# Modulated block: RWKV-style mixing, top-k sparse attention, product-key expert lookup

A Trainium2 kernel in Tile, and a series of changes to it. Each change is traced through the code, then its result is given.

`run` prepares constants and modulation rows, then takes group s (one 128-token tile) and group p (two tiles) through `front_h`, `rwkv`, `dsa`, `mix` and `peer_select`, and at the end calls `peer_sparse` for every tile. The tensor engine multiplies streamed weights into PSUM banks, with the float32 operands of most of these products split into high and low parts beforehand, and the scalar and vector engines evacuate the sums. Most SBUF tiles share four size classes, `c8`, `c4`, `c2` and `c1`, each with a fixed number of slots, while the expert indices `e` and weights `gw` have tags of their own. The residual and the normalised rows go through DRAM tiles to `peer_sparse`, which gathers expert rows by indirect DMA and accumulates them on the vector engine. The framework generates the semaphores from the tile accesses and reuses a slot only after its tile's last access.

## The inputs

The reference program's inputs, by name, type and shape:

~~~text
x_prompt: float32 [1, 256, 1024]
x_sample: float32 [8, 16, 1024]
c_prompt: float32 [1, 1024]
c_sample: float32 [8, 1024]
cache_k: float32 [1, 8, 256, 16, 64]
cache_v: float32 [1, 8, 256, 16, 64]
cache_kidx: float32 [1, 8, 256, 64]
state_wkv: float32 [1, 8, 16, 64, 64]
state_shift: float32 [1, 8, 3360]
w_ada: float32 [1, 1024, 6144]
b_ada: float32 [1, 6144]
norm1_w: float32 [1, 1024]
w_in: float32 [1, 1024, 9064]
b_gate: float32 [1, 2048]
mu_rw: float32 [1, 3360]
w0: float32 [1, 1024]
w_up: float32 [1, 64, 1024]
a0: float32 [1, 1024]
a_up: float32 [1, 64, 1024]
g_up: float32 [1, 160, 1024]
k_k: float32 [1, 1024]
k_a: float32 [1, 1024]
r_k: float32 [1, 16, 64]
lnx_w: float32 [1, 1024]
lnx_b: float32 [1, 1024]
q_norm_w: float32 [1, 64]
k_norm_w: float32 [1, 64]
w_proj_a: float32 [1, 1024, 1024]
w_proj_b: float32 [1, 1024, 1024]
w_out: float32 [1, 1024, 1024]
norm2_w: float32 [1, 1024]
w_pq: float32 [1, 1024, 1024]
peer_keys: float32 [1, 8, 2, 128, 64]
peer_u: float32 [1, 16384, 1024]
peer_v: float32 [1, 16384, 1024]
~~~

## The kernel

This version passes the check below. Parts that the changes do not touch are left out, as marked.

~~~python
import math
from contextlib import ExitStack
import numpy as np
import concourse.bass as bass
import concourse.tile as tile
import concourse.bacc as bacc
from concourse import mybir
from concourse.bass_utils import run_bass_kernel_spmd
F32 = mybir.dt.float32
F32R = mybir.dt.float32r
BF16 = mybir.dt.bfloat16
I32 = mybir.dt.int32
U32 = mybir.dt.uint32
AF = mybir.ActivationFunctionType
OP = mybir.AluOpType
AX = mybir.AxisListType
EPS = 1e-6
GN_EPS = 64e-5
DEC = math.exp(-0.5)
BIG = 1.0e30
MARK = -3.0e38
RW, DSA, GATE = 3360, 3656, 2048
C_WA = 3072
C_Q = RW
C_K = RW + 1024
C_V = RW + 2048
C_QI = RW + 3072
C_KI = RW + 3584
C_G = RW + DSA
# ... lines 30 to 85 left out
CPACK, COFF = const_pack()
def layout(inp):
    f = {k: np.asarray(v) for k, v in inp.items()}
    A = {}
# ... lines 90 to 117 left out
    A["cpack"] = CPACK
    return {k: np.ascontiguousarray(v) for k, v in A.items()}
OUTS = {
    "y": (384, 1024), "wkv_p": (128, 8, 64), "wkv_s": (128, 8, 8, 64), "sh_p": (128, 27), "sh_s": (128, 8, 27),
    "k": (384, 1024), "v": (384, 1024), "ki": (384, 64),
}
class Group:
    def __init__(self, name):
        self.s = name == "s"
        self.n = name
        self.NT = 128 if self.s else 256
        self.T0 = 0 if self.s else 128
        self.tiles = 1 if self.s else 2
        self.nseq = 8 if self.s else 1
        self.Tq = 16 if self.s else 256
        self.UL = 128 if self.s else 64
        self.NU = self.NT // self.UL
class K:
    def __init__(self, ctx, tc, I, O, dbg=None, stop=None):
# ... lines 137 to 139 left out
        P = lambda name, bufs=1, **kw: ctx.enter_context(tc.tile_pool(name=name, bufs=bufs, **kw))
        self.const = P("const")
        self.pool = P("work")
        self.psum = P("psum", space=bass.MemoryType.PSUM)
        self.dram = P("dram", space=bass.MemoryType.DRAM)
        self.uid = 0
    CLS = {"c8": (8300, 6), "c4": (4160, 15), "c2": (2304, 12), "c1": (1104, 7)}
    OWN = ("w", "whi", "wlo")
    def t(self, shape, dt=F32, tag="b4", bufs=1, own=False):
        self.uid += 1
        n = int(np.prod(shape[1:])) * mybir.dt.size(dt)
        if not own and tag not in self.OWN and n > 256:
            for c in ("c1", "c2", "c4", "c8"):
                if n <= self.CLS[c][0]:
                    return self.pool.tile(shape, dt, name=f"{tag}_{self.uid}", tag=c, bufs=self.CLS[c][1])
            raise ValueError((tag, n))
        return self.pool.tile(shape, dt, name=f"{tag}_{self.uid}", tag=tag, bufs=bufs)
    def ps(self, shape, tag="mm", bufs=3, dt=F32):
        self.uid += 1
        return self.psum.tile(shape, dt, name=f"{tag}_{self.uid}", tag=tag, bufs=bufs)
    def dt_(self, shape):
        self.uid += 1
        return self.dram.tile(shape, F32, name=f"d{self.uid}")
    def tap(self, name, ap):
        if name in self.dbg:
            self.nc.sync.dma_start(self.dbg[name], ap)
    def mm(self, out, l, r, start=True, stop=True, tp=None):
        kw = {} if tp is None else dict(tile_position=tp)
        return self.nc.tensor.matmul(out, l, r, start=start, stop=stop, skip_group_check=True, **kw)
    def setup(self):
        nc = self.nc
        cp = self.const.tile([128, CPACK.shape[1]], F32, name="cpack")
        nc.sync.dma_start(cp, self.I["cpack"])
        self.c = {}
        for k, (o, shp) in COFF.items():
            n = int(np.prod(shp))
            ap = cp[:, o:o + n]
            if len(shp) == 2:
# ... lines 178 to 182 left out
        cols = self.const.tile([128, 75], F32, name="cols")
# ... lines 184 to 189 left out
        self.omka = self.const.tile([128, 8], F32, name="omka")
        nc.vector.tensor_scalar(self.omka, self.col["ka"], -1.0, 1.0, op0=OP.mult, op1=OP.add)
        self.eps = self.const.tile([128, 4], F32, name="eps")
        for i, v in enumerate((EPS, 1e-12, GN_EPS, 0.0)):
            nc.vector.memset(self.eps[:, i:i + 1], v)
        self.idb = self.const.tile([128, 128], BF16, name="idb")
        nc.vector.tensor_copy(self.idb, self.ident)
        self.expb = self.const.tile([128, 8, 8, 16], BF16, name="expb")
        nc.vector.tensor_tensor(self.expb, self.c["blk"].unsqueeze(2).unsqueeze(3).to_broadcast([128, 8, 8, 16]),
                                self.c["dtt"].unsqueeze(1).unsqueeze(1).to_broadcast([128, 8, 8, 16]), op=OP.mult)
        rn = self.const.tile([128, 128], F32, name="qkn")
        nc.sync.dma_start(rn, self.I["rows"][:, 5120:5248].to_broadcast([128, 128]))
        self.rt = self.const.tile([128, 3, 2, 4, 32], F32, name="rt")
# ... lines 203 to 211 left out
        self.rt0 = self.const.tile([128, 3, 4, 32], F32, name="rt0")
        for i in range(3):
# ... lines 214 to 216 left out
            nc.vector.tensor_copy(self.rt0[:, i, 3], rope[:, i, 1])
    def wstream(self, w, c0, n, split=True):
        nc = self.nc
        for kk in range(4):
# ... lines 221 to 229 left out
            else:
                for j in range(2):
                    yield kk * 2 + j, wt[:, j, :n], None
    def split(self, src, shape, tag="sp"):
        hi = self.t(shape, F32R, tag=tag + "h")
        lo = self.t(shape, F32R, tag=tag + "l")
        self.nc.scalar.activation(hi, src, AF.Copy)
        self.nc.vector.tensor_tensor(lo, src, hi, op=OP.subtract)
        return hi, lo
    def nat(self, g, w, c0, n, LT, outs=None, tag="mm"):
        hi, lo = LT
        ps = outs or [self.ps([128, 512], tag=tag)[:, :n] for _ in range(g.tiles)]
        for k, whi, wlo in self.wstream(w, c0, n):
            for i in range(g.tiles):
                lh, ll = hi[:, k, i * 128:(i + 1) * 128], lo[:, k, i * 128:(i + 1) * 128]
                self.mm(ps[i], lh, whi, start=(k == 0), stop=False)
                self.mm(ps[i], lh, wlo, start=False, stop=False)
                self.mm(ps[i], ll, whi, start=False, stop=(k == 7))
        return ps
    def tposed(self, g, w, c0, n, hT, LT):
        nch = -(-n // 128)
        per = 512 // g.NT
        tiles = [self.ps([128, per, g.NT]) for _ in range(-(-nch // per))]
        res = [tiles[c // per][:, c % per] for c in range(nch)]
        for k, whi, wlo in self.wstream(w, c0, n, split=not g.s):
            for c in range(nch):
                m = min(128, n - c * 128)
                o = res[c][:m]
                st = k == 0 and c % per == 0
                if g.s:
                    self.mm(o, whi[:, c * 128:c * 128 + m], hT[:, k], start=st, stop=(k == 7))
                else:
                    self.mm(o, whi[:, c * 128:c * 128 + m], LT[0][:, k], start=st, stop=False)
                    self.mm(o, whi[:, c * 128:c * 128 + m], LT[1][:, k], start=False, stop=False)
                    self.mm(o, wlo[:, c * 128:c * 128 + m], LT[0][:, k], start=False, stop=(k == 7))
        return res, tiles
    def mod(self):
        nc = self.nc
        cT = self.t([128, 8, 9], tag="cT")
        nc.sync.dma_start(cT, self.I["cT"])
        sg = self.t([128, 8, 9], tag="cS")
        nc.scalar.activation(sg, cT, AF.Sigmoid)
        nc.vector.tensor_tensor(sg, sg, cT, op=OP.mult)
        st = self.t([128, 8, 18], F32R, tag="cst")
        nc.vector.tensor_copy(st[:, :, 0:9], sg)
        nc.vector.tensor_tensor(st[:, :, 9:18], sg, st[:, :, 0:9], op=OP.subtract)
        self.modd = self.dt_([19, 6144])
        self.modA = {}
        scT = self.const.tile([128, 2, 8, 9], F32, name="scT")
        order = [0, 1, 2, 3, 4, 5, 6, 7, 8, 9, 10, 11]
        for bl in order:
            p = self.ps([128, 512])
            for k, whi, wlo in self.wstream(self.I["w_ada"], bl * 512, 512):
                self.mm(p[:18], st[:, k], whi, start=(k == 0), stop=False)
                self.mm(p[:18], st[:, k], wlo, start=False, stop=(k == 7))
            mr = self.t([32, 512], tag="mr", bufs=2)
            nc.scalar.activation(mr[:18], p[:18], AF.Copy)
            nc.sync.dma_start(mr[18:19], self.I["b_ada"][:, bl * 512:(bl + 1) * 512])
            if bl < 4:
                q = self.ps([128, 4, 9], tag="tr", bufs=2)
                for c in range(4):
                    self.mm(q[:, c], mr[:19, c * 128:(c + 1) * 128], self.c["sel"][:19])
                nc.vector.tensor_copy(scT[:, bl // 2, (bl % 2) * 4:(bl % 2) * 4 + 4], q)
            else:
                nc.sync.dma_start(self.modd[:, bl * 512:(bl + 1) * 512], mr[:19])
        self.h1B = scT[:, 0]
        self.h1A = self.const.tile([128, 8, 9], F32, name="h1A")
        nc.vector.scalar_tensor_tensor(self.h1A, scT[:, 1], 1.0, self.col["n1"].unsqueeze(2).to_broadcast([128, 8, 9]),
                                       op0=OP.add, op1=OP.mult)
# ... lines 299 to 309 left out
    def rstd(self, ss, n, scale, epsi):
        nc = self.nc
        r = self.t([128, n], tag="rs", bufs=4)
        nc.scalar.activation(r, ss, AF.Sqrt, scale=scale, bias=self.eps[:, epsi:epsi + 1])
        nc.vector.reciprocal(r, r)
        return r
    def transpose8(self, src, dst, engine="s"):
        nc = self.nc
        for hb in range(2):
            p = self.ps([128, 4, 128], tag="tr", bufs=2)
            for c in range(4):
                nc.tensor.transpose(p[:, c], src[:, (hb * 4 + c) * 128:(hb * 4 + c + 1) * 128], self.ident)
            if engine == "s":
                nc.scalar.activation(dst[:, hb * 4:hb * 4 + 4], p, AF.Copy)
            else:
                nc.vector.tensor_copy(dst[:, hb * 4:hb * 4 + 4], p)
    def front_h(self, g):
        nc = self.nc
        g.x = []
        hT = self.t([128, 8, g.NT], tag="hT")
        for i in range(g.tiles):
            x = self.t([128, 1024], tag="x")
            nc.sync.dma_start(x, self.I["x"][g.T0 + i * 128:g.T0 + (i + 1) * 128])
            xn = self.t([128, 1024], tag="xn", bufs=2)
            ss = self.t([128, 1], tag="ss", bufs=4)
            nc.scalar.activation(xn, x, AF.Square, accum_out=ss)
            r = self.rstd(ss, 1, 1.0 / 1024, 0)
            nc.vector.tensor_scalar(xn, x, r, None, op0=OP.mult)
            for hb in range(2):
                p = self.ps([128, 4, 128], tag="tr", bufs=2)
                for c in range(4):
                    nc.tensor.transpose(p[:, c], xn[:, (hb * 4 + c) * 128:(hb * 4 + c + 1) * 128], self.ident)
                if g.s:
                    o = hT[:, hb * 4:hb * 4 + 4].rearrange("p c (b t) -> p c b t", t=16)
                    bc = lambda a: a[:, hb * 4:hb * 4 + 4, :8].unsqueeze(3).to_broadcast([128, 4, 8, 16])
                    nc.vector.tensor_tensor(o, p.rearrange("p c (b t) -> p c b t", t=16), bc(self.h1A), op=OP.mult)
                    nc.vector.tensor_tensor(o, o, bc(self.h1B), op=OP.add)
                else:
                    for c in range(4):
                        cc = hb * 4 + c
                        nc.scalar.activation(hT[:, cc, i * 128:(i + 1) * 128], p[:, c], AF.Identity,
                                             scale=self.h1A[:, cc, 8:9], bias=self.h1B[:, cc, 8:9])
        g.hT = hT
        g.LT = self.split(hT, [128, 8, g.NT], tag="hs")
    def shifted(self, g, c0, ch0, n, tag):
        nc = self.nc
        nch = -(-n // 128)
        L = g.Tq + 1
        per = 512 // g.NT
        res, tiles = self.tposed(g, self.I["w_in"], c0, n, g.hT, g.LT)
        pt = self.t([128, 4, g.nseq, L], tag="pt", bufs=1)
        X = self.t([128, 4, g.NT], tag=tag)
        if g.s:
            for c in range(nch):
                nc.vector.tensor_copy(pt[:, c, :, 0], self.shT[:, :, ch0 + c])
        else:
            nc.vector.memset(pt[:, :, :, 0], 0.0)
        full = n // 128
        parts = []
        for b in range(len(tiles)):
            lo, hi = b * per, min((b + 1) * per, full)
            if hi > lo:
                parts.append((128, lo, hi, tiles[b][:, :hi - lo]))
        if full < nch:
            parts.append((n - full * 128, full, nch, tiles[full // per][:, full % per:full % per + 1]))
        for m, lo, hi, ap in parts:
            for c in range(lo, hi):
                nc.scalar.activation(pt[:m, c, :, 1:], ap[:m, c - lo].rearrange("p (b t) -> p b t", t=g.Tq), AF.Copy)
            d = X[:m, lo:hi].rearrange("p c (b t) -> p c b t", t=g.Tq)
            for c in range(lo, hi):
                nc.vector.tensor_tensor(d[:, c - lo], pt[:m, c, :, 0:g.Tq], pt[:m, c, :, 1:L], op=OP.subtract)
                nc.vector.scalar_tensor_tensor(d[:, c - lo], d[:, c - lo], self.col["mu"][:m, ch0 + c:ch0 + c + 1],
                                               pt[:m, c, :, 1:L], op0=OP.mult, op1=OP.add)
                nc.vector.tensor_copy(g.last[:m, :, ch0 + c], pt[:m, c, :, L - 1])
        return X
    def psum4(self, g, tag="mm", bufs=3):
        per = 512 // g.NT
        tiles = [self.ps([128, per, g.NT], tag=tag, bufs=bufs) for _ in range(4 // per)]
        return [(t, j * per) for j, t in enumerate(tiles)], [tiles[c // per][:, c % per] for c in range(4)]
    def rwkv(self, g):
        nc = self.nc
        g.last = self.t([128, g.nseq, 27], tag="last")
        nc.vector.memset(g.last, 0.0)
        if g.s:
            self.shT = self.t([128, 8, 27], tag="shT")
            nc.sync.dma_start(self.shT, self.I["shT"])
        self.wup = self.t([128, 1024], tag="wup")
        nc.sync.dma_start(self.wup, self.I["wup2"])
        self.gup = self.t([128, 1024], tag="gup")
        self.gup2 = self.t([32, 1024], tag="gup2")
        nc.sync.dma_start(self.gup, self.I["gup"][:128])
        nc.sync.dma_start(self.gup2, self.I["gup"][128:160])
        XW = self.shifted(g, C_WA, 24, 288, "XW")
        nc.scalar.activation(XW[0:64, 0], XW[0:64, 0], AF.Tanh)
        nc.scalar.activation(XW[:, 1], XW[:, 1], AF.Sigmoid)
        nc.scalar.activation(XW[:32, 2], XW[:32, 2], AF.Sigmoid)
        g.oaT = self.t([128, 8, g.NT], tag="oaT")
        for hg in range(2):
            self.rwkv_half(g, hg, XW)
        self.nc.sync.dma_start(self.O["sh_s"] if g.s else self.O["sh_p"], g.last if g.s else g.last[:, 0])
    def rwkv_half(self, g, hg, XW):
        nc = self.nc
        NT, UL, NU = g.NT, g.UL, g.NU
        h4 = hg * 4
        V = lambda t: t.rearrange("p c (u l) -> p c u l", l=UL)
        R = lambda tag: self.t([128, 4, NT], tag=tag)
        r = self.shifted(g, hg * 512, h4, 512, "Xr")
        k = self.shifted(g, 1024 + hg * 512, 8 + h4, 512, "Xk")
        v = self.shifted(g, 2048 + hg * 512, 16 + h4, 512, "Xv")
        sig, a = R("sig"), R("ra")
        for (dst, rows, bias) in ((sig, 0, "w0"), (a, 64, "a0")):
            _, pc = self.psum4(g)
            for c in range(4):
                cg = h4 + c
                self.mm(pc[c], self.wup[rows:rows + 64, cg * 128:(cg + 1) * 128], XW[rows:rows + 64, 0])
                nc.scalar.activation(dst[:, c], pc[c], AF.Sigmoid, bias=self.col[bias][:, cg:cg + 1])
        cs = R("cs")
        for c in range(4):
            nc.vector.tensor_tensor_scan(cs[:, c], self.c["scs" if g.s else "scp"], sig[:, c], 0.0, op0=OP.mult, op1=OP.add)
        nc.vector.tensor_tensor(sig, cs, sig, op=OP.subtract)
        nc.scalar.activation(sig, sig, AF.Exp, scale=-DEC)
# ... lines 431 to 449 left out
        AR = self.t([128, 4, NU, 2, UL], tag="AR")
# ... lines 451 to 454 left out
        for c in range(4):
            nc.vector.tensor_scalar(a[:, c], a[:, c], self.col["ka"][:, h4 + c:h4 + c + 1],
                                    self.omka[:, h4 + c:h4 + c + 1], op0=OP.mult, op1=OP.add)
        nc.vector.tensor_tensor(k, k, a, op=OP.mult)
        for c in range(4):
            nc.vector.scalar_tensor_tensor(a[:, c], r[:, c], self.col["rk"][:, h4 + c:h4 + c + 1], k[:, c],
                                           op0=OP.mult, op1=OP.mult)
        nc.vector.tensor_tensor(k, k, Di, op=OP.mult)
        step = 16 if g.s else 64
        DC = self.t([128, 4, 8], tag="DC")
        nu = NT // step
        nc.vector.tensor_copy(DC[:, :, :nu], cs.rearrange("p c (u l) -> p c u l", l=step)[:, :, :, step - 1])
        MBs, MKs = [], []
        mask = self.c["ms" if g.s else "mp"]
        W2 = 2 * UL
        for i in range(g.tiles):
            for src, lst, tg in ((kk, MBs, "MB"), (k, MKs, "MK")):
                M = self.t([128, 8, W2], tag=tg, bufs=1 if g.s else 1)
                Mv = M.rearrange("p (c q) x -> p c q x", q=2)
                lst.append(M)
                nper = 512 // W2
                for par in range(2):
                    pr = slice(64 * par, 64 * par + 64)
                    for c0 in range(0, 4, nper):
                        p = self.ps([128, nper, W2], tag="ax", bufs=3)
# ... lines 480 to 489 left out
    def rwkv_tile(self, g, hg, i, AR, bT, kT, vT, rkk, MB, MK, DC, XW):
        nc = self.nc
        UL, NU = g.UL, g.NU
# ... lines 493 to 495 left out
        for src, tg in ((bT, "bn"), (kT, "kn"), (vT, "vn")):
            o = self.t([128, 512], tag=tg)
            p = self.ps([128, 4, 128], tag="tr", bufs=2)
            for c in range(4):
                nc.tensor.transpose(p[:, c], src[:, c, tok], self.ident)
            nc.scalar.activation(o, p.rearrange("p a b -> p (a b)"), AF.Copy)
            nat.append(o)
        bn, kn, vn = nat
        TT = self.rwkv_inverse(g, MB)
        U = self.t([128, 512], tag="U")
        if g.s:
            self.rwkv_chain_s(g, hg, AR, MB, MK, TT, bn, kn, vn, U, DC)
        else:
            self.rwkv_chain_p(g, hg, i, AR, MB, MK, TT, bn, kn, vn, U, DC)
        y = g.y
        pb = self.ps([128, 8], tag="tr", bufs=2)
        for c in range(4):
            self.mm(pb, rkk[:, c, tok], self.c["ind"][:, c], start=(c == 0), stop=(c == 3))
        bon = self.t([128, 8], tag="bon")
        nc.vector.tensor_copy(bon, pb)
        H = lambda t: t.rearrange("p (h d) -> p h d", d=64)
        B8 = lambda s: s.unsqueeze(2).to_broadcast([128, 8, 64])
        sm = self.t([128, 8], tag="gnm")
        nc.vector.tensor_reduce(out=sm, in_=H(y), op=OP.add, axis=AX.X)
        nc.vector.tensor_scalar(sm, sm, 1.0 / 64, None, op0=OP.mult)
        nc.vector.tensor_tensor(H(y), H(y), B8(sm), op=OP.subtract)
        sq = self.t([128, 512], tag="gsq")
# ... lines 523 to 544 left out
    def rwkv_inverse(self, g, MB):
        nc = self.nc
        UL = g.UL
        sc = self.dt_([128, 8, UL])
        nc.sync.dma_start(sc, MB[:, :, 0:UL])
        NL = self.t([64, 16, 16], tag="NL")
# ... lines 551 to 553 left out
        T = self.t([64, 16, 16], tag="TL")
        X = self.t([64, 16, 16], tag="TX")
# ... lines 556 to 561 left out
        TT = self.t([128, 8, UL], tag="TT")
# ... lines 563 to 565 left out
        for q in range(8):
            c0 = (16 * q) % UL
            nc.sync.dma_start(TT[16 * q:16 * q + 16, :, c0:c0 + 16], sx[q].rearrange("h s t -> s h t"))
        if g.s:
            return TT
        TN = self.t([128, 8, UL], tag="TN")
        pT = self.ps([128, 8, 64], tag="tr", bufs=2)
        for h in range(8):
            for c in range(2):
                rr = slice(64 * c, 64 * c + 64)
                self.mm(pT[rr, h], TT[rr, h], self.ident[rr, rr], tp=(64 * c, 64 * c))
        nc.scalar.activation(TN, pT, AF.Copy)
        for lev, mk in enumerate(("ma", "mb")):
            NO = self.t([128, 8, UL], tag="NO")
            nc.vector.tensor_tensor(NO, MB[:, :, 0:UL], self.c[mk].unsqueeze(1).to_broadcast([128, 8, UL]), op=OP.mult)
            px = self.ps([128, 8, 64], tag="ax", bufs=3)
            for h in range(8):
                for c in range(2):
                    rr = slice(64 * c, 64 * c + 64)
                    self.mm(px[rr, h], NO[rr, h], TN[rr, h], tp=(64 * c, 64 * c))
            X2 = self.t([128, 8, UL], tag="NX")
            nc.scalar.activation(X2, px, AF.Copy)
# ... lines 588 to 601 left out
    def rwkv_chain_p(self, g, hg, i, AR, MB, MK, TT, bn, kn, vn, U, DC):
# ... lines 603 to 609 left out
        W = self.t([128, 512], tag="W")
# ... lines 611 to 643 left out
    def rwkv_chain_s(self, g, hg, AR, MB, MK, TT, bn, kn, vn, U, DC):
# ... lines 645 to 658 left out
        W = self.t([128, 512], tag="W")
# ... lines 660 to 690 left out
    def rope(self, dst, x, tab, n):
        nc = self.nc
        B = lambda j: tab[:, j:j + 1].to_broadcast([128, n, 32])
# ... lines 694 to 699 left out
    def dsa(self, g):
        nc = self.nc
        I, O = self.I, self.O
        H = lambda t: t.rearrange("p (h d) -> p h d", d=64)
# ... lines 704 to 709 left out
        qiT = self.t([64, 8, 8, 16], tag="qiT") if g.s else self.t([128, 4, 256], tag="qiT")
        ps = self.nat(g, I["w_in"], C_QI, 512, g.LT)
        for i in range(g.tiles):
            qr = self.t([128, 8, 64], tag="qr", bufs=2)
            self.rope(qr, H(ps[i]), self.rt0[:, ti(i)], 8)
            if g.s:
                for hb in range(2):
                    p = self.ps([64, 4, 128], tag="tr", bufs=2)
                    for h in range(4):
                        self.mm(p[:, h], qr[:, hb * 4 + h], self.ident)
                    nc.scalar.activation(qiT[:, :, hb * 4:hb * 4 + 4].rearrange("p b h t -> p h b t"),
                                         p.rearrange("p h (b t) -> p h b t", t=16), AF.Copy)
            else:
                p = self.ps([128, 4, 128], tag="tr", bufs=2)
                for c in range(4):
                    nc.tensor.transpose(p[:, c], qr[:, 2 * c:2 * c + 2].rearrange("p a b -> p (a b)"), self.ident)
                nc.scalar.activation(qiT[:, :, i * 128:(i + 1) * 128], p, AF.Copy)
        kiT = self.t([128, g.NT], tag="kiT")
        wi = []
        ps = self.nat(g, I["w_in"], C_KI, 72, g.LT)
        for i in range(g.tiles):
            kr = self.t([128, 2, 64], tag="kr", bufs=2)
            self.rope(kr[:, 0:1], H(ps[i][:, 0:64]), self.rt0[:, ti(i)], 1)
            nc.vector.tensor_copy(kr[:, 1], kr[:, 0])
            nc.sync.dma_start(O["ki"][rows(i)], kr[:, 0])
            w = self.t([128, 8], tag="wi", bufs=2)
            nc.scalar.activation(w, ps[i][:, 64:72], AF.Copy, scale=512 ** -0.5)
            wi.append(w)
            p = self.ps([128, 128], tag="tr", bufs=2)
            nc.tensor.transpose(p, kr.rearrange("p a b -> p (a b)"), self.ident)
            nc.scalar.activation(kiT[:, i * 128:(i + 1) * 128], p, AF.Copy)
        masks = self.index_s(g, qiT, kiT, wi[0]) if g.s else self.index_p(g, qiT, kiT, wi)
        vn = [self.t([128, 1024], tag=f"vv{i}") for i in range(g.tiles)]
        for which, c0 in ((1, C_K), (0, C_Q), (2, C_V)):
            for hb in range(2):
                ps = self.nat(g, I["w_in"], c0 + hb * 512, 512, g.LT)
                for i in range(g.tiles):
                    cols = slice(hb * 512, (hb + 1) * 512)
                    if which == 2:
                        nc.scalar.activation(vn[i][:, cols], ps[i], AF.Copy)
                        nc.sync.dma_start(O["v"][rows(i), cols], vn[i][:, cols])
                        continue
                    sq = self.t([128, 512], tag="qsq", bufs=2)
                    nc.scalar.activation(sq, ps[i], AF.Square)
# ... lines 754 to 762 left out
                    for c in range(4):
                        nc.tensor.transpose(p[:, c], kr[:, 2 * c:2 * c + 2].rearrange("p a b -> p (a b)"), self.ident)
                    hs = slice(hb * 4, hb * 4 + 4)
                    if which == 1:
                        nc.scalar.activation(kT[:, hs, i * 128:(i + 1) * 128], p, AF.Copy)
                    elif g.s:
                        pv = p.rearrange("p c (b t) -> p c b t", t=16)
                        nc.scalar.activation(qT[0:64, hs, :, 0], pv[0:64], AF.Copy)
                        nc.scalar.activation(qT[64:128, hs, :, 1], pv[64:128], AF.Copy)
                    else:
                        nc.scalar.activation(qT[:, hs, i * 128:(i + 1) * 128], p, AF.Copy)
        g.obT = self.t([128, 8, g.NT], tag="obT")
        if g.s:
            self.attend_s(g, qT, kT, vn[0], masks)
        else:
            self.attend_p(g, qT, kT, vn, masks)
    def select(self, work, rounds):
        nc = self.nc
        for _ in range(rounds):
            m8 = self.t([128, 8], tag="m8", bufs=2)
            nc.vector.max(m8, work)
            nc.vector.match_replace(out=work, in_to_replace=m8, in_values=work, imm_value=MARK)
    def index_p(self, g, qiT, kiT, wi):
        nc = self.nc
        out = []
        for i in range(2):
# ... lines 789 to 804 left out
            nc.vector.memset(sc[0:64, n - 64:n], -BIG)
            self.select(sc[:, :n], 8)
            mk = self.t([128, 256], BF16, tag="mk", bufs=2)
            nc.vector.tensor_scalar(mk[:, :n], sc[:, :n], MARK, -BIG, op0=OP.not_equal, op1=OP.mult)
            out.append(mk)
        return out
    def index_s(self, g, qiT, kiT, wi):
        nc = self.nc
        cki = self.t([64, 8, 256], tag="cki")
        nc.sync.dma_start(cki, self.I["cKI"])
        p = self.ps([128, 128], tag="tr", bufs=2)
        self.mm(p[:8], wi, self.ident)
        wT = self.t([8, 128], tag="wT")
        nc.vector.tensor_copy(wT, p[:8])
        pe = self.ps([128, 8, 16], tag="tr", bufs=2)
        self.mm(pe.rearrange("p a b -> p (a b)"), self.c["e8"][:8], wT)
        LW = self.t([128, 8, 8, 16], tag="LW")
        nc.gpsimd.memset(LW, 0.0)
        for b in range(8):
            nc.vector.tensor_tensor(LW[:, b, b], pe[:, b], self.c["dtt"], op=OP.mult)
        psc = self.ps([128, 272], tag="mm")
        for b in range(8):
# ... lines 827 to 846 left out
    def attend_p(self, g, qT, kT, vn, masks):
        nc = self.nc
        for i in range(2):
            n = 128 * (i + 1)
            nk = i + 1
            tok = slice(i * 128, (i + 1) * 128)
            ob = self.t([128, 1024], tag="ob")
            for hq in range(4):
                pv = self.ps([128, 4, 64], tag="tr", bufs=2)
                sm = self.t([128, 4], tag="asum", bufs=2)
                for par in range(2):
                    pr = slice(64 * par, 64 * par + 64)
                    p = self.ps([128, 2, 256], tag="ax", bufs=3)
                    for j in range(2):
                        q = 2 * hq + j
                        self.mm(p[:, j, :n], qT[pr, q, tok], kT[pr, q, :n], start=True, stop=False, tp=(64 * par, 0))
                        self.mm(p[:, j, :n], self.idb, masks[i][:, :n], start=False, stop=True)
                    mx = self.t([128, 2], tag="amx", bufs=2)
                    nc.vector.tensor_reduce(out=mx, in_=p[:, :, :n], op=OP.max, axis=AX.X)
                    nc.vector.tensor_scalar(mx, mx, -0.125, None, op0=OP.mult)
                    e = self.t([128, 2, 256], tag="ae", bufs=2)
                    for j in range(2):
                        nc.scalar.activation(e[:, j, :n], p[:, j, :n], AF.Exp, scale=0.125, bias=mx[:, j:j + 1],
                                             accum_out=sm[:, 2 * j + par:2 * j + par + 1])
                    pt = self.ps([128, 2, 2, 128], tag="ax", bufs=3)
                    for j in range(2):
                        for kc in range(nk):
                            nc.tensor.transpose(pt[:, j, kc], e[:, j, kc * 128:(kc + 1) * 128], self.ident)
                    et = self.t([128, 2, 2, 128], tag="aet", bufs=2)
                    nc.vector.tensor_copy(et[:, :, :nk], pt[:, :, :nk])
                    for j in range(2):
                        h = 4 * hq + 2 * j + par
                        for kc in range(nk):
                            self.mm(pv[:, 2 * j + par], et[:, j, kc], vn[kc][:, h * 64:(h + 1) * 64],
                                    start=(kc == 0), stop=(kc == nk - 1))
                nc.vector.reciprocal(sm, sm)
                nc.vector.tensor_tensor(ob[:, hq * 256:(hq + 1) * 256].rearrange("p (h d) -> p h d", d=64), pv,
                                        sm.unsqueeze(2).to_broadcast([128, 4, 64]), op=OP.mult)
            self.transpose8(ob, g.obT[:, :, tok])
    def attend_s(self, g, qT, kT, vn, mk):
        nc = self.nc
        for b in range(8):
            KT = self.t([128, 8, 256], tag="cKT", bufs=2)
            nc.sync.dma_start(KT, self.I["cKT"][b])
            CV = self.t([128, 2, 1024], tag="cV", bufs=2)
            nc.sync.dma_start(CV, self.I["cV"][b].rearrange("(k p) c -> p k c", p=128))
            for hf in range(2):
                p = self.ps([128, 384], tag="ax", bufs=3)
                for pp in range(4):
                    q = hf * 4 + pp
                    l = qT[:, q, b].rearrange("p a t -> p (a t)")
                    o = p[32 * pp:32 * pp + 32]
                    self.mm(o[:, 0:256], l, KT[:, q], start=True, stop=False, tp=(0, 32 * pp))
                    self.mm(o[:, 256:384], l, kT[:, q], start=False, stop=False, tp=(0, 32 * pp))
                self.mm(p, self.expb[:, b].rearrange("p h t -> p (h t)"), mk, start=False, stop=True)
                mx = self.t([128, 1], tag="smx", bufs=2)
                nc.vector.tensor_reduce(out=mx, in_=p, op=OP.max, axis=AX.X)
                nc.vector.tensor_scalar(mx, mx, -0.125, None, op0=OP.mult)
                e = self.t([128, 384], tag="se", bufs=2)
                sm = self.t([128, 1], tag="ssm", bufs=2)
                nc.scalar.activation(e, p, AF.Exp, scale=0.125, bias=mx, accum_out=sm)
                nc.vector.reciprocal(sm, sm)
                pt = self.ps([128, 3, 128], tag="ax", bufs=3)
                for kc in range(3):
                    nc.tensor.transpose(pt[:, kc], e[:, kc * 128:(kc + 1) * 128], self.ident)
                et = self.t([128, 3, 128], tag="set", bufs=2)
                nc.vector.tensor_copy(et, pt)
                pv = self.ps([128, 128], tag="tr", bufs=2)
                for pp in range(4):
                    q = hf * 4 + pp
                    for kc in range(3):
                        src = CV[:, kc, q * 128:(q + 1) * 128] if kc < 2 else vn[:, q * 128:(q + 1) * 128]
                        self.mm(pv[32 * pp:32 * pp + 32], et[:, kc, 32 * pp:32 * pp + 32], src,
                                start=(kc == 0), stop=(kc == 2), tp=(0, 32 * pp))
                rp = self.t([128, 2], tag="srp", bufs=2)
                nc.vector.tensor_scalar(rp, self.c["par"], sm, None, op0=OP.mult)
                o = self.t([128, 64], tag="so", bufs=2)
                nc.vector.tensor_scalar(o, pv[:, 0:64], rp[:, 0:1], None, op0=OP.mult)
                nc.vector.scalar_tensor_tensor(o, pv[:, 64:128], rp[:, 1:2], o, op0=OP.mult, op1=OP.add)
                po = self.ps([128, 4, 2, 16], tag="tr", bufs=2)
                for par in range(2):
                    self.mm(po[64 * par:64 * par + 64].rearrange("p a b c -> p (a b c)"), o, self.ident, tp=(0, 64 * par))
                dst = g.obT[:, hf * 4:hf * 4 + 4, b * 16:b * 16 + 16]
                for par in range(2):
                    pr = slice(64 * par, 64 * par + 64)
                    nc.scalar.activation(dst[pr], po[pr, :, par], AF.Copy)
    def mix(self, g):
        nc = self.nc
        I = self.I
        m = [self.t([128, 1024], tag=f"m{i}") for i in range(g.tiles)]
        sa = self.split(g.oaT, [128, 8, g.NT], tag="oas")
        sb = self.split(g.obT, [128, 8, g.NT], tag="obs")
        for br, (src, w) in enumerate(((sa, "w_proj_a"), (sb, "w_proj_b"))):
            for hb in range(2):
# ... lines 941 to 945 left out
                for i in range(g.tiles):
                    ga = self.t([128, 512], tag="ga", bufs=2)
                    nc.vector.tensor_tensor(ga, ps[i], bg, op=OP.add)
                    nc.scalar.activation(ga, ga, AF.Sigmoid)
                    gt.append(ga)
                ps = self.nat(g, I[w], hb * 512, 512, src)
                for i in range(g.tiles):
                    if br == 0:
                        nc.vector.tensor_tensor(m[i][:, cols], gt[i], ps[i], op=OP.mult)
                    else:
                        nc.vector.tensor_tensor(gt[i], gt[i], ps[i], op=OP.mult)
                        nc.vector.tensor_tensor(m[i][:, cols], m[i][:, cols], gt[i], op=OP.add)
        mT = self.t([128, 8, g.NT], tag="mT")
        for i in range(g.tiles):
            self.transpose8(m[i], mT[:, :, i * 128:(i + 1) * 128])
        sm = self.split(mT, [128, 8, g.NT], tag="oas")
        g.x = []
        for i in range(g.tiles):
            x = self.t([128, 1024], tag="x")
            g.x.append(x)
            nc.sync.dma_start(x, I["x"][g.T0 + i * 128:g.T0 + (i + 1) * 128])
        g1 = self.modrow(g, 2, "tr")
        g1s = self.t([128, 1024], tag="g1s")
        for b in range(2):
            nc.scalar.activation(g1s[:, b * 512:(b + 1) * 512], g1[b], AF.Copy)
        for hb in range(2):
            cols = slice(hb * 512, hb * 512 + 512)
            ps = self.nat(g, I["w_out"], hb * 512, 512, sm)
            for i in range(g.tiles):
# ... lines 975 to 986 left out
        for b in range(2):
            nc.scalar.activation(B2[:, b * 512:(b + 1) * 512], pb[b], AF.Copy)
        g.h2 = []
        h2T = self.t([128, 8, g.NT], tag="mT")
        for i in range(g.tiles):
            h2 = self.t([128, 1024], tag=f"h2{g.n}{i}")
            ss = self.t([128, 1], tag="ss", bufs=4)
            nc.scalar.activation(h2, g.x[i], AF.Square, accum_out=ss)
            r = self.rstd(ss, 1, 1.0 / 1024, 0)
            nc.vector.scalar_tensor_tensor(h2, g.x[i], r, A2, op0=OP.mult, op1=OP.mult)
            nc.vector.tensor_tensor(h2, h2, B2, op=OP.add)
            d = self.dt_([2, 128, 1024])
            nc.sync.dma_start(d[0], g.x[i])
            nc.sync.dma_start(d[1], h2)
            g.h2.append(d)
            self.transpose8(h2, h2T[:, :, i * 128:(i + 1) * 128])
        g.h2T = h2T
    def peer_select(self, g):
        nc = self.nc
        sp = self.split(g.h2T, [128, 8, g.NT], tag="obs")
        if not hasattr(self, "keysT"):
            self.keysT = self.const.tile([128, 8, 128], F32, name="keysT")
            nc.sync.dma_start(self.keysT, self.I["keysT"])
        qp = self.t([128, 8, g.NT], tag="qpT")
        for hb in range(2):
            per = 512 // g.NT
            tiles = [self.ps([128, per, g.NT]) for _ in range(4 // per)]
            for k, whi, wlo in self.wstream(self.I["w_pq"], hb * 512, 512):
# ... lines 1015 to 1023 left out
        for i in range(g.tiles):
# ... lines 1025 to 1064 left out
            for half in range(2):
                oh = self.t([128, 8, 16, 16], tag="poh")
                nc.vector.tensor_tensor(oh, jf[:, half].unsqueeze(3).to_broadcast([128, 8, 16, 16]),
                                        self.c["io16"].unsqueeze(1).unsqueeze(1).to_broadcast([128, 8, 16, 16]), op=OP.is_equal)
                nc.vector.tensor_tensor(oh, oh, sif[:, half].unsqueeze(2).to_broadcast([128, 8, 16, 16]), op=OP.mult)
                nc.vector.tensor_reduce(out=idx[:, half], in_=oh, op=OP.add, axis=AX.X)
            ef = self.t([128, 128], tag="pef")
            nc.vector.scalar_tensor_tensor(ef, idx[:, 0].rearrange("p a b -> p (a b)"), 128.0,
                                           idx[:, 1].rearrange("p a b -> p (a b)"), op0=OP.mult, op1=OP.add)
            e = self.t([128, 128], I32, tag=f"pe{g.n}{i}", own=True)
            nc.vector.tensor_copy(e, ef)
            gw = self.t([128, 8, 16], tag=f"pg{g.n}{i}", own=True)
            nc.vector.tensor_tensor(gw, fv, fv[:, :, 0:1].to_broadcast([128, 8, 16]), op=OP.subtract)
            nc.scalar.activation(gw, gw, AF.Exp)
            sm = self.t([128, 8], tag="pgs")
            nc.vector.tensor_reduce(out=sm, in_=gw, op=OP.add, axis=AX.X)
            nc.vector.reciprocal(sm, sm)
            nc.vector.tensor_tensor(gw, gw, sm.unsqueeze(2).to_broadcast([128, 8, 16]), op=OP.mult)
            g.e.append(e)
            g.g.append(gw)
    def peer_sparse(self, g, i):
        nc = self.nc
        e, gw = g.e[i], g.g[i].rearrange("p a b -> p (a b)")
        h2 = self.t([128, 1024], tag="h2")
        nc.sync.dma_start(h2, g.h2[i][1])
        acc = self.t([128, 1024], tag="acc")
        NB = 4
        scr = self.t([128, 1024], tag="scr")
        def gather(src, j):
            u = self.t([128, 1024], tag="gat", bufs=4)
            nc.gpsimd.indirect_dma_start(out=u, out_offset=None, in_=src,
                                         in_offset=bass.IndirectOffsetOnAxis(ap=e[:, j:j + 1], axis=0))
            return u
        for j0 in range(0, 128, NB):
            dots = self.t([128, NB], tag="dots", bufs=3)
            for j in range(NB):
                u = gather(self.I["pu"], j0 + j)
                nc.vector.scalar_tensor_tensor(scr, u, 1.0, h2, op0=OP.mult, op1=OP.mult, accum_out=dots[:, j:j + 1])
            nc.scalar.activation(dots, dots, AF.Gelu_apprx_tanh)
            nc.vector.tensor_tensor(dots, dots, gw[:, j0:j0 + NB], op=OP.mult)
            for j in range(NB):
                v = gather(self.I["pv"], j0 + j)
                if j0 + j == 0:
                    nc.vector.tensor_scalar(acc, v, dots[:, j:j + 1], None, op0=OP.mult)
                else:
                    nc.vector.scalar_tensor_tensor(acc, v, dots[:, j:j + 1], acc, op0=OP.mult, op1=OP.add)
        g2 = self.modrow(g, 5, "tr")
        for b in range(2):
            cols = slice(b * 512, b * 512 + 512)
            nc.vector.tensor_tensor(acc[:, cols], acc[:, cols], g2[b], op=OP.mult)
        x1 = self.t([128, 1024], tag="x1")
        nc.sync.dma_start(x1, g.h2[i][0])
        nc.vector.tensor_tensor(acc, acc, x1, op=OP.add)
        nc.sync.dma_start(self.O["y"][g.T0 + i * 128:g.T0 + (i + 1) * 128], acc)
    def run(self):
        self.setup()
        self.mod()
        gs = []
        for n in ("s", "p"):
            g = Group(n)
            self.front_h(g)
            if self.stop == "h":
                continue
            self.rwkv(g)
            if self.stop == "rwkv":
                continue
            self.dsa(g)
            if self.stop == "dsa":
                continue
            self.mix(g)
            self.peer_select(g)
            gs.append(g)
        if self.stop is None:
            for g in gs:
                for i in range(g.tiles):
                    self.peer_sparse(g, i)
def build(tc, I, O, dbg=None, stop=None):
    with ExitStack() as ctx:
        K(ctx, tc, I, O, dbg, stop).run()
def kernel(**inputs):
    arrays = layout(inputs)
    nc = bacc.Bacc("TRN2", target_bir_lowering=False, num_devices=1)
    I = {n: nc.dram_tensor("in_" + n, a.shape, mybir.dt.from_np(a.dtype), kind="ExternalInput").ap() for n, a in arrays.items()}
    O = {n: nc.dram_tensor("out_" + n, s, F32, kind="ExternalOutput").ap() for n, s in OUTS.items()}
# ... lines 1149 to 1163 left out
~~~

## The check

Each version is built for the chip and then run in the instruction-level simulator with its race detector on. The run must end, and the outputs must be finite and agree with the reference within bounds. A version can fail by a data race (a PSUM bank conflict among them), a semaphore race, a deadlock, NaN or inf, wrong values, a read of memory that it has not written, or a refusal by the build. The simulator fills memory that was never written with NaN and refuses most reads of bytes that still belong to an earlier tile. Tile gives a tile its slot at its first write; tiles of one tag take their slots in the order in which the code first writes them, while other ready work may be reordered; a deadlock over slots is found when the kernel is built.

## Change 1, to the kernel above

This one passes the check and is taken as given; a later change starts from it.

~~~diff
--- before.py
+++ after.py
@@ -1112,14 +1112,11 @@
         for b in range(2):
             cols = slice(b * 512, b * 512 + 512)
             nc.vector.tensor_tensor(acc[:, cols], acc[:, cols], g2[b], op=OP.mult)
-        x1 = self.t([128, 1024], tag="x1")
-        nc.sync.dma_start(x1, g.h2[i][0])
-        nc.vector.tensor_tensor(acc, acc, x1, op=OP.add)
+        nc.vector.tensor_tensor(acc, acc, g.x[i], op=OP.add)
         nc.sync.dma_start(self.O["y"][g.T0 + i * 128:g.T0 + (i + 1) * 128], acc)
     def run(self):
         self.setup()
         self.mod()
-        gs = []
         for n in ("s", "p"):
             g = Group(n)
             self.front_h(g)
@@ -1133,11 +1130,10 @@
                 continue
             self.mix(g)
             self.peer_select(g)
-            gs.append(g)
-        if self.stop is None:
-            for g in gs:
-                for i in range(g.tiles):
-                    self.peer_sparse(g, i)
+            if self.stop == "sel":
+                continue
+            for i in range(g.tiles):
+                self.peer_sparse(g, i)
 def build(tc, I, O, dbg=None, stop=None):
     with ExitStack() as ctx:
         K(ctx, tc, I, O, dbg, stop).run()
~~~

## Change 2, to the kernel above

~~~diff
--- before.py
+++ after.py
@@ -255,11 +255,10 @@
             for c in range(nch):
                 m = min(128, n - c * 128)
                 o = res[c][:m]
-                st = k == 0 and c % per == 0
                 if g.s:
-                    self.mm(o, whi[:, c * 128:c * 128 + m], hT[:, k], start=st, stop=(k == 7))
+                    self.mm(o, whi[:, c * 128:c * 128 + m], hT[:, k], start=(k == 0), stop=(k == 7))
                 else:
-                    self.mm(o, whi[:, c * 128:c * 128 + m], LT[0][:, k], start=st, stop=False)
+                    self.mm(o, whi[:, c * 128:c * 128 + m], LT[0][:, k], start=(k == 0), stop=False)
                     self.mm(o, whi[:, c * 128:c * 128 + m], LT[1][:, k], start=False, stop=False)
                     self.mm(o, wlo[:, c * 128:c * 128 + m], LT[0][:, k], start=False, stop=(k == 7))
         return res, tiles
@@ -351,6 +350,7 @@
                                              scale=self.h1A[:, cc, 8:9], bias=self.h1B[:, cc, 8:9])
         g.hT = hT
         g.LT = self.split(hT, [128, 8, g.NT], tag="hs")
+        self.tap(g.n + "hT", hT)
     def shifted(self, g, c0, ch0, n, tag):
         nc = self.nc
         nch = -(-n // 128)
@@ -407,6 +407,7 @@
         for hg in range(2):
             self.rwkv_half(g, hg, XW)
         self.nc.sync.dma_start(self.O["sh_s"] if g.s else self.O["sh_p"], g.last if g.s else g.last[:, 0])
+        self.tap(g.n + "oaT", g.oaT)
     def rwkv_half(self, g, hg, XW):
         nc = self.nc
         NT, UL, NU = g.NT, g.UL, g.NU
~~~

In tposed, every chunk's first matmul now sets start at k == 0, rather than only the first chunk of each PSUM tile, and two tap calls are added. Two things are to be checked: whether each chunk's k == 0 sum is still accumulated onto at k == 1 after its bank neighbours' start matmuls, and whether the tap calls leave hT and g.oaT untouched when dbg names neither.

`tposed` takes PSUM tiles of shape `[128, per, g.NT]` with `per = 512 // g.NT`, so two chunks of group p or four of group s fill one 2 KiB bank, and the chunk loop runs inside the k loop. The Trainium skill, on its page "PSUM — Partial Sum Buffer", states that a starting matmul clears the written bits of the whole bank on every quadrant it writes, and that a matmul without start overwrites where the bit is clear.

In the 512-column calls m is 128, so each start covers all four quadrants. At k = 0 chunk 0 sets its bits, and chunk 1's start clears them. At k = 1 chunk 0 has start false, finds clear bits and overwrites its k = 0 sum. One chunk of two in group p and three of four in group s lose one eighth of the contraction.

`tap` acts only under `if name in self.dbg:`, and then reads its argument as a DMA source, so it alters neither tensor. `shifted` carries the damaged sums into r, k, v and `g.last`, and from there into the state, shift and `y` outputs.

Verdict: it gives wrong values.

Result: the version gave wrong values.

~~~text
output 0 (1, 256, 1024): relative error 1.061e+00 (under 2e-2 is asked for); farthest at (0, 71, 426): 39.50396728515625 for -64.14750671386719
output 1 (8, 16, 1024): relative error 1.162e+00 (under 2e-2 is asked for); farthest at (4, 10, 282): -90.68621063232422 for 21.88861656188965
output 2 (1, 1, 16, 64, 64): relative error 3.809e-01 (under 2e-2 is asked for); farthest at (0, 0, 4, 4, 38): -1.7308838367462158 for -6.69619083404541
output 3 (1, 1, 3360): relative error 2.669e-01 (under 2e-2 is asked for); farthest at (0, 0, 2099): 0.26904746890068054 for -1.0872809886932373
output 4 (1, 1, 256, 16, 64): relative error 2.414e-06 (under 2e-2 is asked for); farthest at (0, 0, 218, 0, 1): -0.5849595665931702 for -0.5847917199134827
[cut]
~~~

## Change 3, on top of change 1

This one passes the check and is taken as given; later changes start from it.

~~~diff
--- before.py
+++ after.py
@@ -121,6 +121,7 @@
     "y": (384, 1024), "wkv_p": (128, 8, 64), "wkv_s": (128, 8, 8, 64), "sh_p": (128, 27), "sh_s": (128, 8, 27),
     "k": (384, 1024), "v": (384, 1024), "ki": (384, 64),
 }
+MARKS = []
 class Group:
     def __init__(self, name):
         self.s = name == "s"
@@ -166,6 +167,8 @@
     def mm(self, out, l, r, start=True, stop=True, tp=None):
         kw = {} if tp is None else dict(tile_position=tp)
         return self.nc.tensor.matmul(out, l, r, start=start, stop=stop, skip_group_check=True, **kw)
+    def mark(self, name):
+        MARKS.append((int(self.nc.get_next_instruction_name().split("-")[1]), name))
     def setup(self):
         nc = self.nc
         cp = self.const.tile([128, CPACK.shape[1]], F32, name="cpack")
@@ -351,12 +354,15 @@
                                              scale=self.h1A[:, cc, 8:9], bias=self.h1B[:, cc, 8:9])
         g.hT = hT
         g.LT = self.split(hT, [128, 8, g.NT], tag="hs")
+        self.tap(g.n + "hT", hT)
     def shifted(self, g, c0, ch0, n, tag):
         nc = self.nc
         nch = -(-n // 128)
         L = g.Tq + 1
         per = 512 // g.NT
+        self.mark(g.n + " rw_w")
         res, tiles = self.tposed(g, self.I["w_in"], c0, n, g.hT, g.LT)
+        self.mark(g.n + " rw_shift")
         pt = self.t([128, 4, g.nseq, L], tag="pt", bufs=1)
         X = self.t([128, 4, g.NT], tag=tag)
         if g.s:
@@ -407,6 +413,7 @@
         for hg in range(2):
             self.rwkv_half(g, hg, XW)
         self.nc.sync.dma_start(self.O["sh_s"] if g.s else self.O["sh_p"], g.last if g.s else g.last[:, 0])
+        self.tap(g.n + "oaT", g.oaT)
     def rwkv_half(self, g, hg, XW):
         nc = self.nc
         NT, UL, NU = g.NT, g.UL, g.NU
@@ -416,6 +423,7 @@
         r = self.shifted(g, hg * 512, h4, 512, "Xr")
         k = self.shifted(g, 1024 + hg * 512, 8 + h4, 512, "Xk")
         v = self.shifted(g, 2048 + hg * 512, 16 + h4, 512, "Xv")
+        self.mark(g.n + " rw_elem")
         sig, a = R("sig"), R("ra")
         for (dst, rows, bias) in ((sig, 0, "w0"), (a, 64, "a0")):
             _, pc = self.psum4(g)
@@ -464,6 +472,7 @@
         DC = self.t([128, 4, 8], tag="DC")
         nu = NT // step
         nc.vector.tensor_copy(DC[:, :, :nu], cs.rearrange("p c (u l) -> p c u l", l=step)[:, :, :, step - 1])
+        self.mark(g.n + " rw_M")
         MBs, MKs = [], []
         mask = self.c["ms" if g.s else "mp"]
         W2 = 2 * UL
@@ -501,13 +510,16 @@
             nc.scalar.activation(o, p.rearrange("p a b -> p (a b)"), AF.Copy)
             nat.append(o)
         bn, kn, vn = nat
+        self.mark(g.n + " rw_inv")
         TT = self.rwkv_inverse(g, MB)
+        self.mark(g.n + " rw_chain")
         U = self.t([128, 512], tag="U")
         if g.s:
             self.rwkv_chain_s(g, hg, AR, MB, MK, TT, bn, kn, vn, U, DC)
         else:
             self.rwkv_chain_p(g, hg, i, AR, MB, MK, TT, bn, kn, vn, U, DC)
         y = g.y
+        self.mark(g.n + " rw_post")
         pb = self.ps([128, 8], tag="tr", bufs=2)
         for c in range(4):
             self.mm(pb, rkk[:, c, tok], self.c["ind"][:, c], start=(c == 0), stop=(c == 3))
@@ -738,7 +750,9 @@
             p = self.ps([128, 128], tag="tr", bufs=2)
             nc.tensor.transpose(p, kr.rearrange("p a b -> p (a b)"), self.ident)
             nc.scalar.activation(kiT[:, i * 128:(i + 1) * 128], p, AF.Copy)
+        self.mark(g.n + " index")
         masks = self.index_s(g, qiT, kiT, wi[0]) if g.s else self.index_p(g, qiT, kiT, wi)
+        self.mark(g.n + " qkv")
         vn = [self.t([128, 1024], tag=f"vv{i}") for i in range(g.tiles)]
         for which, c0 in ((1, C_K), (0, C_Q), (2, C_V)):
             for hb in range(2):
@@ -772,10 +786,12 @@
                     else:
                         nc.scalar.activation(qT[:, hs, i * 128:(i + 1) * 128], p, AF.Copy)
         g.obT = self.t([128, 8, g.NT], tag="obT")
+        self.mark(g.n + " attend")
         if g.s:
             self.attend_s(g, qT, kT, vn[0], masks)
         else:
             self.attend_p(g, qT, kT, vn, masks)
+        self.tap(g.n + "obT", g.obT)
     def select(self, work, rounds):
         nc = self.nc
         for _ in range(rounds):
@@ -958,6 +974,7 @@
         mT = self.t([128, 8, g.NT], tag="mT")
         for i in range(g.tiles):
             self.transpose8(m[i], mT[:, :, i * 128:(i + 1) * 128])
+        self.tap(g.n + "mT", mT)
         sm = self.split(mT, [128, 8, g.NT], tag="oas")
         g.x = []
         for i in range(g.tiles):
@@ -1080,6 +1097,8 @@
             nc.vector.tensor_reduce(out=sm, in_=gw, op=OP.add, axis=AX.X)
             nc.vector.reciprocal(sm, sm)
             nc.vector.tensor_tensor(gw, gw, sm.unsqueeze(2).to_broadcast([128, 8, 16]), op=OP.mult)
+            self.tap(f"{g.n}e{i}", e)
+            self.tap(f"{g.n}g{i}", gw.rearrange("p a b -> p (a b)"))
             g.e.append(e)
             g.g.append(gw)
     def peer_sparse(self, g, i):
@@ -1112,24 +1131,34 @@
         for b in range(2):
             cols = slice(b * 512, b * 512 + 512)
             nc.vector.tensor_tensor(acc[:, cols], acc[:, cols], g2[b], op=OP.mult)
-        nc.vector.tensor_tensor(acc, acc, g.x[i], op=OP.add)
+        x1 = self.t([128, 1024], tag="x1")
+        nc.sync.dma_start(x1, g.h2[i][0])
+        nc.vector.tensor_tensor(acc, acc, x1, op=OP.add)
         nc.sync.dma_start(self.O["y"][g.T0 + i * 128:g.T0 + (i + 1) * 128], acc)
     def run(self):
+        self.mark("setup")
         self.setup()
+        self.mark("mod")
         self.mod()
         for n in ("s", "p"):
             g = Group(n)
+            self.mark(n + " h")
             self.front_h(g)
             if self.stop == "h":
                 continue
+            self.mark(n + " rwkv")
             self.rwkv(g)
             if self.stop == "rwkv":
                 continue
+            self.mark(n + " dsa")
             self.dsa(g)
             if self.stop == "dsa":
                 continue
+            self.mark(n + " mix")
             self.mix(g)
+            self.mark(n + " select")
             self.peer_select(g)
+            self.mark(n + " sparse")
             if self.stop == "sel":
                 continue
             for i in range(g.tiles):
~~~

## Change 4, on top of change 3

~~~diff
--- before.py
+++ after.py
@@ -1140,13 +1140,12 @@
         self.setup()
         self.mark("mod")
         self.mod()
+        gs = []
         for n in ("s", "p"):
             g = Group(n)
-            self.mark(n + " h")
             self.front_h(g)
             if self.stop == "h":
                 continue
-            self.mark(n + " rwkv")
             self.rwkv(g)
             if self.stop == "rwkv":
                 continue
@@ -1158,11 +1157,12 @@
             self.mix(g)
             self.mark(n + " select")
             self.peer_select(g)
-            self.mark(n + " sparse")
-            if self.stop == "sel":
-                continue
-            for i in range(g.tiles):
-                self.peer_sparse(g, i)
+            gs.append(g)
+        if self.stop is None:
+            self.mark("sparse")
+            for g in gs:
+                for i in range(g.tiles):
+                    self.peer_sparse(g, i)
 def build(tc, I, O, dbg=None, stop=None):
     with ExitStack() as ctx:
         K(ctx, tc, I, O, dbg, stop).run()
~~~

The change collects the groups in gs, runs peer_sparse for all of them after the group loop, and removes or renames some marks. Two things are to be checked: whether e and gw of group s keep their own slots and values while group p is processed, and whether each g.h2[i] DRAM tile stays intact until peer_sparse loads h2 and x1 from it.

`e` and `gw` are requested with `own=True`, so `t` skips the `CLS` search and uses the tags `f"pe{g.n}{i}"` and `f"pg{g.n}{i}"` with `bufs=1`. One tile in group s and two in group p make six tags, and group p's carry another letter, so none of its tiles competes for `pes0` or `pgs0`. The handles sit in `g.e` and `g.g` of the s object. `g = Group(n)` builds a second object, and p's stages receive only that one. Both s tiles therefore keep slot and value until `peer_sparse` reads them.

`dt_` raises `self.uid` and names each DRAM tile `f"d{self.uid}"`, so the three `d` tiles are separate, as they are in the kernel above, which also reads them after both groups and passes. `mix` fills `d[0]` and `d[1]`; `peer_sparse` loads `x1` and `h2` from them, so neither `g.x[i]` nor the SBUF `h2` of `mix` has to keep a size-class slot for it through group p. The Trainium skill's page "DMA: Bandwidth & Descriptors" makes the completion semaphore the order between dependent DMAs, and the tracked access to `d` supplies that wait.

`gs` holds s and p, so three calls write `y` from rows 0, 128 and 256, which covers all 384.

Verdict: it passes the check.

Result: the version passed the check.

## Change 5, on top of change 3

~~~diff
--- before.py
+++ after.py
@@ -1140,6 +1140,7 @@
         self.setup()
         self.mark("mod")
         self.mod()
+        gs = []
         for n in ("s", "p"):
             g = Group(n)
             self.mark(n + " h")
@@ -1150,19 +1151,16 @@
             self.rwkv(g)
             if self.stop == "rwkv":
                 continue
-            self.mark(n + " dsa")
             self.dsa(g)
             if self.stop == "dsa":
                 continue
-            self.mark(n + " mix")
             self.mix(g)
-            self.mark(n + " select")
             self.peer_select(g)
-            self.mark(n + " sparse")
-            if self.stop == "sel":
-                continue
-            for i in range(g.tiles):
-                self.peer_sparse(g, i)
+            gs.append(g)
+        if self.stop is None:
+            for g in gs:
+                for i in range(g.tiles):
+                    self.peer_sparse(g, i)
 def build(tc, I, O, dbg=None, stop=None):
     with ExitStack() as ctx:
         K(ctx, tc, I, O, dbg, stop).run()
~~~

The change moves the peer_sparse calls out of the group loop into a second loop over gs, and drops the dsa, mix, select and sparse marks. Two things are to be checked: whether g.h2[i] in DRAM still holds both halves of group s when peer_sparse reads them after group p, and whether e and gw of every group hold separate slots until their last gather.

In `mix` every tile calls `d = self.dt_([2, 128, 1024])`, and `dt_` names it `f"d{self.uid}"` after `self.uid += 1`, so group s's one tile and group p's two lie in three DRAM regions, as in the kernel above, which also reads them after both groups and passes. `nc.sync.dma_start(d[0], g.x[i])` and `nc.sync.dma_start(d[1], h2)` fill the halves. The handle is kept in `g.h2` of the s object, while p's stages get the object that the second `g = Group(n)` built. Both halves of s are intact when the second loop loads them, and neither `g.x[i]` nor the SBUF `h2` of `mix` has to keep a size-class slot for that loop. The Trainium skill's page "DMA: Bandwidth & Descriptors" requires a wait on the store's completion before a dependent load, and the tracked access to `d` generates it.

`e` and `gw` pass `own=True`, which bypasses the size classes. Their tags are `pes0`, `pep0`, `pep1`, `pgs0`, `pgp0` and `pgp1`: six tags with one slot and one tile each. None of these six tiles waits behind another for a slot, and each `e` stays held through its 256 gathers, 128 from `pu` and 128 from `pv`.

The dropped `mark` calls asked `nc` for its next instruction name and appended to a Python list; they issued no instruction. With `stop` left at `None`, the second loop makes all three `peer_sparse` calls.

Verdict: it passes the check.

Result: the version passed the check.
